# A change to a kernel

A Trainium2 kernel in raw Bass. Each change is traced through the code before it is run; then its result is given, and at the end why.

## The inputs

From the reference program:

~~~python
D_MODEL = 1024
BATCH = 1
SEQ = 512
DEPTH = 2
GRID_W = 64
CTX_LEN = 256
N_MIXERS = 4
GROUP_W = D_MODEL // N_MIXERS
MIX_W = N_MIXERS * GROUP_W
HEAD_DIM = 64
N_FOURIER = GROUP_W // HEAD_DIM
N_DIFF = GROUP_W // HEAD_DIM
DIFF_QK = HEAD_DIM // 2
DIFF_V = HEAD_DIM
N_NA = GROUP_W // HEAD_DIM
NA_KH_MAX = 8
NA_KW = 16
N_GMLP = GROUP_W // HEAD_DIM
CHUNK = 128
D_FF = 2816
CONV_W = 3
ROPE_BASE = 10000.0
Q_BLOCK = 128
EPS = 1e-6
IN_W = GROUP_W + 3 * GROUP_W + 3 * GROUP_W + 2 * GROUP_W
A_HEADS = 8
A_KV_HEADS = 2
A_HEAD_DIM = 64
A_WIDTH = A_HEADS * A_HEAD_DIM
IDX_HEADS = 8
IDX_DIM = 32
TOPK_MAX = 256
ROPE_THETA = 500000.0
ROPE_FRACTION = 4
SC_WIDTH = 512
SC_CONV = 3
RW_HEADS = 8
RW_HEAD_DIM = 64
RW_WIDTH = RW_HEADS * RW_HEAD_DIM
RW_W_LORA = 64
RW_A_LORA = 64
RW_G_LORA = 128
RW_IN = 3 * RW_WIDTH + RW_W_LORA + RW_A_LORA + RW_G_LORA
RW_GN_EPS = 64e-5
N_BRANCH = 3
BRANCH_WIDTH = 512
FFN_CONV = 3
RMS_EPS = 1e-6
POS_OFFSET_MAX = 4096
N_IN = sum(IN_SIZES)
def setup_inputs(seed=0):
    out = dict(first_inputs(seed))
    for name, value in second_inputs(seed + 1).items():
        if name != "x":
            out[name + "_2"] = value
    return out
def setup_inputs(seed=0):
    import zlib
    import numpy as np
    out = dict(_drawn_inputs(seed))
    spreads = {}
    factors = {'g_mix': 4.42,
     'g_ffn': 3.213,
     'diff_qn': 8.0,
     'diff_kn': 8.0,
     'diff_subln': 19.977,
     'na_qn': 8.0,
     'na_kn': 8.0,
     'na_rpb': 44.782,
     'gmlp_norm': 7.207,
     'gmlp_b': 7.324,
     'ffn_conv_b': 3.436,
     'b_gate_2': 7.65,
     'rw_k_k_2': 197.639,
     'rw_ln_w_2': 40.448,
     'rw_ln_b_2': 36.51,
     'norm_ffn_2': 13.396,
     'norm_final_2': 23.195,
     'norm_mix_2': 2.927,
     'rw_r_k_2': 3.626}
    for name, (base, spread) in spreads.items():
        noise = np.random.default_rng([zlib.crc32(name.encode()), seed]).standard_normal(out[name].shape)
        drawn = base * np.exp(spread * noise) if base else spread * noise
        out[name] = jnp.asarray(drawn.astype(out[name].dtype))
    for name, factor in factors.items():
        out[name] = (out[name] * factor).astype(out[name].dtype)
    return out
~~~

## The kernel

This version passes the check below. Parts that the changes do not touch are left out, as marked.

~~~python
from contextlib import ExitStack
import math
import numpy as np
import concourse.bass as bass
from concourse import mybir
F32 = mybir.dt.float32
F32R = mybir.dt.float32r
I32 = mybir.dt.int32
ALU = mybir.AluOpType
ACT = mybir.ActivationFunctionType
AX = mybir.AxisListType.X
MUL, ADD, SUB, MAXO, MINO = ALU.mult, ALU.add, ALU.subtract, ALU.max, ALU.min
P = 128
TL, TC = 512, 256
NEG = -1.0e30
# ... lines 16 to 39 left out
def constant_columns():
    cd, sd = dft(64, 0.125)
    parts = {"ident": np.eye(P, dtype=np.float32), "b32": block_ones(32, 1 / 32), "b64": block_ones(64, 1 / 64),
# ... lines 43 to 48 left out
        parts[name] = m
# ... lines 50 to 55 left out
    parts["win"] = np.tile(np.where(win, 0.0, -NEG).astype(np.float32), (2, 1))
# ... lines 57 to 59 left out
    parts["cos1"] = np.tile(np.cos(ang).T.astype(np.float32), (8, 1))
    parts["sin1"] = np.tile(np.sin(ang).T.astype(np.float32), (8, 1))
    for name, period, half in (("invA", 64, 8), ("invI", 32, 4)):
        inv = (np.float32(500000.0) ** (-np.arange(half, dtype=np.float32) * np.float32(2.0) / np.float32(2 * half)))
# ... lines 64 to 67 left out
        parts[name] = col
# ... lines 69 to 79 left out
    at, cols = {}, 0
    for k, v in parts.items():
        at[k] = (cols, v.shape[1])
# ... lines 83 to 105 left out
    def up(self, *point):
        self.count += 1
        assert self.value.setdefault(point, self.count) == self.count, point
        return self.sem, 1
    def at(self, *point):
        return self.sem, self.value[point] if Counting.over else self.value.get(point, 0)
# ... lines 112 to 118 left out
    def wait_ge(self, *pairs):
        for sem, value in pairs:
            if self.seen.get(sem.name, 0) < value:
                self.seen[sem.name] = value
                self.e.wait_ge(sem, value)
def program(nc, d):
    ctx = ExitStack()
    with ctx:
# ... lines 127 to 129 left out
        def signal(name):
            signals[name] = Signal(sem(name))
            return signals[name]
# ... lines 133 to 144 left out
        adab = sb("adab", [P, 2, 1024])
# ... lines 146 to 148 left out
        _, WH, WL = overlay(("hole_w", [P, 4096 + AR], F32), ("WH", [P, 3, 1024], F32R), ("WL", [P, 3, 1024], F32R))
# ... lines 150 to 159 left out
        def C(name):
            a, n = CONST_AT[name]
            return cst[:, a:a + n]
# ... lines 163 to 166 left out
        def bank(i):
            return ps[:, i, :]
# ... lines 169 to 178 left out
        ada_in = [sem(f"ada{i}") for i in range(2)]
# ... lines 180 to 199 left out
        sum_mm, mod_mm, lin_mm, stat_mm, rot_mm, qk_mm, turn_mm, pv_mm, loc_mm, sub_mm, fed = (
            signal(n) for n in ("sum_mm", "mod_mm", "lin_mm", "stat_mm", "rot_mm", "qk_mm", "turn_mm", "pv_mm", "loc_mm",
                                "sub_mm", "fed"))
        idx_mm, rw_mm = signal("idx_mm"), signal("rw_mm")
        silu_a, mod_a, sq_a, norm_a, h_a, lin_a, head_a, loc_a, soft_a, wt_a, pv_a, sub_a, whi_a, split_a, ffn_a, rope_a, idx_a, rw_a, gate_a = (
            signal(n) for n in ("silu_a", "mod_a", "sq_a", "norm_a", "h_a", "lin_a", "head_a", "loc_a", "soft_a", "wt_a", "pv_a", "sub_a",
                                "whi_a", "split_a", "ffn_a", "rope_a", "idx_a", "rw_a", "gate_a"))
# ... lines 207 to 214 stand in the diff
                for g in list(flight):
                    if next(g, None) is None:
                        flight.remove(g)
                if u is not None and next(u, None) is not None:
                    flight.append(u)
# ... lines 220 to 239 left out
        def gpsimd_squares(e, w, tag, k, segs, buf, nbuf, *ready):
            for i, (x, _, n, _) in enumerate(segs):
                if not square_by_act(k, i):
# ... lines 243 to 246 left out
                    e.tensor_tensor(buf(s)[:, 0:n], x[:, k, :], x[:, k, :], MUL).then_inc(*sq_g.up(tag, k, i))
        def tensor_squares(e, w, tag, k, segs, buf, *ready):
            for i, (x, _, n, _) in enumerate(segs):
                w.wait_ge((sq_a if square_by_act(k, i) else sq_g).at(tag, k, i), *ready)
                e.matmul(bank(6 + i)[:, 0:n], C("ones"), buf(k * len(segs) + i)[:, 0:n], start=k == 0,
                         stop=k == 7).then_inc(*sum_mm.up(tag, k, i))
        def scalar_inverse_root(e, w, tag, segs, r, *ready):
            for i, (_, _, n, _) in enumerate(segs):
                w.wait_ge(sum_mm.at(tag, 7, len(segs) - 1), *ready)
                e.activation(r(i)[:, 0:n], bank(6 + i)[:, 0:n], ACT.Ln, bias=C("e6")).then_inc(*norm_a.up("ln", tag, i))
# ... lines 257 to 262 stand in the diff
            e.dma_start(XL[:, :, :], d["xT"]).then_inc(in_x, 16)
            e.dma_start(XC[:, :, :], d["ctxT"]).then_inc(in_ctx, 16)
            e.dma_start(small[:, 0:16], d["cond"]).then_inc(in_cond, 16)
            e.dma_start(lamv, d["lam"]).then_inc(in_lam, 16)
            e.dma_start(bsr, d["gmlp_bs"]).then_inc(in_lam, 16)
            for i in range(8):
                load(e, w, ("ada", 0, i), d["wada"][0, i], 2048, [(mod_mm, (0, i, "part"))])
# ... lines 270 to 273 left out
        def tensor_mod_parts(e, w, li, i, pr, *free):
            w.wait_ge(silu_a.at(), silu_g.at(), *free)
            for b in range(2):
# ... lines 277 to 283 left out
                mm.then_inc(*mod_mm.up(li, i + b, "part"))
        def scalar_mod(e, w, li, i, pr):
            w.wait_ge(mod_mm.at(li, i, "part"), mod_mm.at(li, i + 1, "part"))
            if (li, i) >= (0, 4):
                w.wait_ge(mod_mm.at(li - (i < 4), i - 4 if i >= 4 else i + 20))
            e.activation(modp[:, i // 2 % 2, :], pr, ACT.Copy).then_inc(*mod_a.up(li, i))
        def tensor_mod_sum(e, w, li, i, pr, *free):
            w.wait_ge(mod_a.at(li, i), (in_const, 16), *free)
            for j in range(4):
                mm = e.matmul(pr[:, 2 * j:2 * j + 2], modp[:, i // 2 % 2, 128 * j:128 * j + 128], C("sel"), start=True, stop=True)
            mm.then_inc(*mod_mm.up(li, i))
        def vector_mod(e, w, li, i, pr):
            MOD, GM, GF = mods(li)
            w.wait_ge(mod_mm.at(li, i), (in_vec, 16))
# ... lines 298 to 304 stand in the diff
                e.scalar_tensor_tensor(out=dst, in0=src, scalar=1.0, in1=gb, op0=ADD, op1=MUL).then_inc(*mod_v.up(li, g))
        def tensor_start(e, w):
            for k in range(8):
                tensor_squares(e, w, (0, "mix"), k, segs_of(0), sq_buf0, (in_const, 16))
            for m in range(5):
                if m < 4:
                    tensor_mod_parts(e, w, 0, 2 * m, bank(m % 2), *([mod_a.at(0, 2 * m - 4)] if m >= 2 else []))
                if m:
                    tensor_mod_sum(e, w, 0, 2 * m - 2, bank(2 + m % 2), *([mod_v.at(0, 2 * m - 6)] if m >= 3 else []))
        def scalar_start(e, w):
            w.wait_ge((in_cond, 16))
            w.wait_ge(silu_g.at())
# ... lines 317 to 322 left out
        def gpsimd_start(e, w):
            e.memset(silp[:, :, :], 0.0).then_inc(*silu_g.up())
# ... lines 325 to 333 left out
        def vector_mix_norm(e, w, l):
# ... lines 335 to 340 left out
            for k in range(8):
                w.wait_ge(norm_a.at("inv", (l, "mix"), 0))
# ... lines 343 to 347 left out
            e.tensor_tensor(tiny[:, 84:85], tiny[:, 83:84], tiny[:, 82:83], SUB).then_inc(*lam_v.up(l, "diff"))
            w.wait_ge(lam_v.at(l, "diff"))
# ... lines 350 to 355 left out
        def gpsimd_mix_norm(e, w, l):
            for k in range(8):
                w.wait_ge(norm_a.at("inv", (l, "mix"), 1))
# ... lines 359 to 361 left out
                e.tensor_tensor(u, XC[:, k, :], tmp1(1)[:, 0:256], MUL).then_inc(*u_g.up((l, "mix"), k, 1))
        def scalar_mix_norm(e, w, l):
            MOD, GM, _ = mods(l)
            scalar_inverse_root(e, w, (l, "mix"), mix_segs(l), tmp1, *mix_x_ready(l))
            w.wait_ge(lam_v.at(l, "dot"))
            e.activation(tiny[:, 82:84], tiny[:, 80:82], ACT.Exp).then_inc(*norm_a.up("lam", l))
            w.wait_ge(mod_v.at(l, "g_mix"))
            for k in range(8):
                for i, (_, h, n, s) in enumerate(mix_segs(l)):
                    w.wait_ge((u_g if i else u_v).at((l, "mix"), k, i))
# ... lines 372 to 402 left out
        def h_read(l):
            p, u = len(proj_units(l)) - 1, proj_units(l)[-1]
            return lin_mm.at(l, p, u[3][-1])
# ... lines 406 to 413 left out
        def tensor_project(e, w, l):
# ... lines 415 to 422 left out
            def unit(p, kind, gi, j, parts):
# ... lines 424 to 450 left out
                sq, pr, ones = tmp1(2 + p % 3), two(2), C("b32" if kind[0] == "d" else "b64")
# ... lines 452 to 492 left out
        def scalar_project(e, w, l):
            turns = proj_turns(l)
            def unit(p, kind, gi, j, parts):
# ... lines 496 to 504 left out
                if kind == "u":
                    w.wait_ge(lin_mm.at(l, p, 0))
                    e.activation(PF[:, c, 0:n], two(turns.index((p, 0)) % 2)[:, 0:n], ACT.Gelu_apprx_tanh).then_inc(*lin_a.up(l, p, 0))
                    return
                sq = tmp1(2 + p % 3)[:, 0:n]
                w.wait_ge(lin_v.at(l, p))
                e.activation(sq, PF[:, c, 0:n], ACT.Square).then_inc(*head_a.up("sq", l, p))
# ... lines 512 to 514 left out
                e.activation(sq, two(2)[:, 0:n], ACT.Ln, bias=C("e6")).then_inc(*head_a.up("ln", l, p))
                w.wait_ge(head_a.at("ln", l, p))
                e.activation(sq, sq, ACT.Exp, scale=-0.5).then_inc(*head_a.up("inv", l, p))
            pipeline([unit(p, *u) for p, u in enumerate(proj_units(l))])
            table(e, EXP)
        def gpsimd_project(e, w, l):
            def unit(p, kind, gi, j, parts):
# ... lines 522 to 529 left out
                e.tensor_tensor(x, x, C("cos1"), MUL).then_inc(*rot_g.up(l, p))
# ... lines 531 to 533 left out
            e.tensor_tensor(TB2, C("win").rearrange("p (o x) -> p o x", o=1).to_broadcast([P, 60, 64]), TB2, SUB).then_inc(*tb_g.up(l))
# ... lines 535 to 540 left out
        DIAG = [hcf[:, 1536 + 128 * i:1664 + 128 * i] for i in range(2)]
        def att_units(l):
            qts = [(i, "lat") for i in range(4)] + ([(i, "ctx") for i in range(2)] if l == 0 else [])
            groups = [(jt, *q) for jt in range(2) for q in qts]
            out = []
            for g in range(len(groups) + 1):
                if g < len(groups):
                    out += [(groups[g][0], "diff", hh, *groups[g][1:]) for hh in range(2)]
                if g:
                    out.append((groups[g - 1][0], "na", None, *groups[g - 1][1:]))
            return out
# ... lines 552 to 557 left out
        def turns_of(l, u, a):
            jt, sort, hh, qi, kind = att_units(l)[u]
# ... lines 560 to 567 left out
        def turned_out(l, u):
            return [turn_mm.at(l, u, a, bk) for a in range(2) for _, bk in turns_of(l, u, a)]
        def has_values(l, u):
            return att_units(l)[u][2] != 0
        def weights_to(l, u, a):
            jt, sort, hh, qi, kind = att_units(l)[u]
            before = [x for x in range(u) if att_units(l)[x][1] == sort and has_values(l, x)]
            return WT[sort][a if hh is None else hh], [pv_mm.at(l, before[-1])] if before else []
        def values_before(l, u):
            return max((x for x in range(u) if has_values(l, x)), default=None)
        def last_turned(l):
            u = len(att_units(l)) - 1
            return [turned(l, u, a, bk) for a in range(2) for _, bk in turns_of(l, u, a)]
        def beside_items(l):
            tts = list(range(6 if l == 0 else 4))
            out = [("stat", tts[i:i + 4]) for i in range(0, len(tts), 4)]
            out += [("gm", f, c) for f in range(2) for c in ([(0, 4), (4, 6)] if l == 0 else [(0, 4)])]
            for p in range(2 if l == 0 else 1):
                for f in range(2):
                    for x in ("fc", "fs"):
# ... lines 588 to 594 stand in the diff
                return mod_a.at(it[1], it[2])
            if it[0] == "sum":
                return mod_v.at(it[1], it[2])
            if it[0] == "sqs":
                return sub_a.at(l, it[1], it[2], "ln")
            return loc_a.at(l, *it) if it[0] == "fc" else loc_v.at(l, *it, "out")
        def last_diff(l, j):
# ... lines 602 to 615 stand in the diff
            return Y[:, j, 512 * p:768 if p else 512], adab[:, j - 2, 512 * p:768 if p else 512]
        def sync_attend(e, w, l):
            few = (0, 1, 2)
            load(e, w, ("ws", l), d["gmlp_wsT"][l], 512, [(loc_mm, (l, "gm", 1, (4, 6) if l == 0 else (0, 4)))], slots=few)
            load(e, w, ("fc", l, 0), d["four_l"][0], 2048, [(loc_mm, (l, "fc", 0, 1))], slots=few)
# ... lines 621 to 627 stand in the diff
        def tensor_attend(e, w, l):
            units = att_units(l)
            plan = beside_plan(l)
            bank7 = [it for its in plan for it in its if it[0] in ON_BANK7]
            def scores(u):
                jt, sort, hh, qi, kind = units[u]
                qc = qi * 128 + (512 if kind == "ctx" else 0)
                kcols = [(0, 512), (512, 768)] if kind == "lat" else [(512, 768)]
                kq, kk = ("dq", "dk") if sort == "diff" else ("nq", "nk")
# ... lines 637 to 639 left out
                else:
                    w.wait_ge(h_read(l), proj_taken(l, *proj_turns(l)[-2]), proj_taken(l, *proj_turns(l)[-1]))
                n = 0
                for c, d_ in kcols:
                    for a in range(2):
                        r = slice(64 * hh + 32 * a, 64 * hh + 32 * a + 32) if sort == "diff" else slice(64 * a, 64 * a + 64)
                        mm = e.matmul(two(a)[:, n:n + d_ - c], PF[r, BASE[kq] + jt, qc:qc + 128], PF[r, BASE[kk] + jt, c:d_],
                                      start=True, stop=True)
                        if d_ == 768:
                            mm.then_inc(*qk_mm.up(l, u, a))
                    n += d_ - c
# ... lines 651 to 657 stand in the diff
                        if sort == "diff":
                            mm = e.matmul(out, src, DIAG[u % 2], start=True, stop=True)
                        else:
                            mm = e.transpose(out, src, C("ident"))
                    mm.then_inc(*turn_mm.up(l, u, a, bk))
            def values(u):
                jt, sort, hh, qi, kind = units[u]
                if not has_values(l, u):
                    return
                vb, vk, col = ([0, 1, 2, 3, 4, 5] if kind == "lat" else [4, 5]), *(("dv", 256) if sort == "diff" else ("nv", 512))
                for x in (u - 1, u) if sort == "diff" else (u,):
                    w.wait_ge(*(turned(l, x, a, bk) for a in range(2) for _, bk in turns_of(l, x, a)))
                before = values_before(l, u)
                w.wait_ge(rot_v.at(l, unit_of(l, "dk", 1), "sin") if before is None else pv_a.at(l, before))
# ... lines 672 to 689 left out
            def free7(it):
                x = bank7.index(it)
                w.wait_ge(beside_taken(l, bank7[x - 1]) if x else norm_a.at("inv", (l, "mix"), len(segs_of(0)) - 1))
            def item(it):
                pr = bank(7)
                if it[0] == "half":
                    free7(it[1:])
                    four_part(*it[1:], (0, 1))
                if it[0] not in ON_BANK7:
                    return
                free7(it)
                if it[0] == "parts":
                    tensor_mod_parts(e, w, it[1], it[2], pr)
                elif it[0] == "sum":
                    tensor_mod_sum(e, w, it[1], it[2], pr)
                elif it[0] == "sqs":
                    w.wait_ge(sub_a.at(l, *it[1:], "sq"))
                    buf = sub_part(*it[1:])[1]
                    e.matmul(pr[:, 0:buf.shape[1]], C("b64"), buf, start=True, stop=True).then_inc(*sub_mm.up(l, *it[1:]))
                elif it[0] == "gm":
                    _, f, (a, b) = it
                    wt = ring_buf(("ws", l), 512)
                    w.wait_ge(landed(("ws", l)))
                    for g in (2 * f, 2 * f + 1):
                        for t in range(a, b):
                            w.wait_ge(loc_v.at(l, "v", t))
                            r0 = g % 2 * 64
                            mm = e.matmul(pr[r0:r0 + 64, (t - a) * 128:(t - a) * 128 + 128], PT[:, t, 768 + g * 64:768 + g * 64 + 64],
                                          wt[:, g * 128:g * 128 + 128], start=True, stop=True)
                    mm.then_inc(*loc_mm.up(l, *it))
                elif it[0] == "fp":
                    _, part, f = it
                    n = four(l, part)[1]
                    w.wait_ge(loc_a.at(l, "fc", part, f), loc_v.at(l, "fs", part, f, "out"))
                    e.matmul(pr[:, 0:n], C("cd"), LB[:, 0:n], start=True, stop=False)
                    e.matmul(pr[:, 0:n], C("sd"), LB[:, 512:512 + n], start=False, stop=True).then_inc(*loc_mm.up(l, *it))
                else:
                    four_part(*it, (2, 3) if it[1] == 0 else (0, 1)).then_inc(*loc_mm.up(l, *it))
            n = len(units)
# ... lines 729 to 742 stand in the diff
        def vector_attend(e, w, l):
            units = att_units(l)
            plan = beside_plan(l)
            nlam = tiny[:, 85:86]
            def weights(u):
                jt, sort, hh, qi, kind = units[u]
                least, total, inv, factor = soft_stat(u)
                n = 768 if kind == "lat" else 256
                w.wait_ge(soft_a.at(l, u, "exp", 0), soft_a.at(l, u, "exp", 1))
                e.reciprocal(inv, total).then_inc(*soft_v.up(l, u, "inv"))
# ... lines 753 to 764 stand in the diff
                if u >= 2:
                    w.wait_ge(*turned_out(l, u - 2))
                e.tensor_tensor(E[u % 2][a][:, 0:512].rearrange("p (y x) -> p y x", x=64), two(a)[:, 0:512].rearrange("p (y x) -> p y x", x=64),
                                TB[:, 2 * jt + a, 7 - 2 * qi:15 - 2 * qi, :], ADD).then_inc(*soft_v.up(l, u, "bias", a))
            def least_of(u, a):
                n = 768 if units[u][4] == "lat" else 256
                if biased(units[u]):
                    w.wait_ge(soft_v.at(l, u, "bias", a), soft_a.at(l, u, "ctx", a))
# ... lines 773 to 776 left out
                e.tensor_reduce(soft_stat(u)[0][:, a:a + 1], src, AX, MINO).then_inc(*soft_v.up(l, u, "least", a))
            def take(u, a):
                for blocks, bk in turns_of(l, u, a):
                    if bk == 4:
                        dst, free = weights_to(l, u, a)
                        w.wait_ge(turn_mm.at(l, u, a, bk), *free)
                        c = blocks[0] * 128
                        e.tensor_copy(dst[:, c:c + len(blocks) * 128], bank(bk)[:, 0:len(blocks) * 128]).then_inc(*wt_v.up(l, u, a))
            def item(it):
                if it[0] == "stat":
                    for t in it[1]:
                        w.wait_ge(loc_g.at(l, t))
                        e.tensor_reduce(rs[:, t, :], LB[:, 256 * (t % 4):256 * (t % 4) + 256].rearrange("p (g c) -> p g c", g=4), AX,
                                        ADD).then_inc(*loc_v.up(l, "sum", t))
                    a, b = it[1][0], it[1][-1] + 1
                    w.wait_ge(loc_v.at(l, "sum", b - 1))
                    e.tensor_scalar(rs[:, a:b, :], rs[:, a:b, :], 1 / 64, None, MUL).then_inc(*loc_v.up(l, "mean", a))
                    for t in it[1]:
                        v3 = PT[:, t, 768:1024].rearrange("p (g c) -> p g c", g=4)
                        w.wait_ge(loc_a.at(l, "inv", a))
# ... lines 797 to 801 left out
                if it[0] == "root":
                    y, buf = sub_part(*it[1:])
                    w.wait_ge(sub_a.at(l, *it[1:], "inv"), lam_v.at(l, "subl"))
                    e.scalar_tensor_tensor(out=y, in0=y, scalar=tiny[:, 86:87], in1=buf, op0=MUL, op1=MUL).then_inc(*sub_v.up(l, *it[1:]))
# ... lines 806 to 819 left out
                op, part, f = it
                _, n, c0 = four(l, part)
# ... lines 822 to 825 left out
            n = len(units)
            for s in range(len(plan)):
                if 1 <= s <= n:
                    weights(s - 1)
                if s < n and biased(units[s]):
                    bias(s, 0)
# ... lines 832 to 845 stand in the diff
            def scaled(u):
                least, total, inv, _ = soft_stat(u)
                n = 768 if units[u][4] == "lat" else 256
                if units[u][1] == "na":
                    w.wait_ge(soft_v.at(l, u, "inv"))
                    for a in range(2):
                        x = E[u % 2][a][:, 0:n]
                        w.wait_ge(soft_a.at(l, u, "exp", a))
                        e.activation(x, x, ACT.Copy, scale=inv[:, a:a + 1]).then_inc(*soft_a.up(l, u, "w", a))
            def context(u):
                if u >= 2:
                    w.wait_ge(*turned_out(l, u - 2))
                for a in range(2) if biased(units[u]) else ():
                    w.wait_ge(qk_mm.at(l, u, a))
                    e.activation(E[u % 2][a][:, 512:768], two(a)[:, 512:768], ACT.Copy).then_inc(*soft_a.up(l, u, "ctx", a))
            def exponential(u, a):
                least, total, _, _ = soft_stat(u)
                n = 768 if units[u][4] == "lat" else 256
                x = E[u % 2][a][:, 0:n]
                w.wait_ge(soft_v.at(l, u, "least", a))
                if biased(units[u]):
                    w.wait_ge(soft_a.at(l, u, "ctx", a))
                e.activation(x, x if biased(units[u]) else two(a)[:, 0:n], ACT.Exp, bias=least[:, a:a + 1], scale=-1.0,
                             accum_out=total[:, a:a + 1]).then_inc(*soft_a.up(l, u, "exp", a))
            def take(u, a):
                for blocks, bk in turns_of(l, u, a):
                    if bk == 5:
                        dst, free = weights_to(l, u, a)
                        w.wait_ge(turn_mm.at(l, u, a, bk), *free)
                        c = blocks[0] * 128
                        e.activation(dst[:, c:c + len(blocks) * 128], bank(bk)[:, 0:len(blocks) * 128], ACT.Copy).then_inc(*wt_a.up(l, u, a))
            def mixed(u):
                jt, sort, hh, qi, kind = units[u]
                if has_values(l, u):
                    qc = qi * 128 + (512 if kind == "ctx" else 0)
                    w.wait_ge(pv_mm.at(l, u))
                    e.activation(Y[:, (2 if sort == "diff" else 4) + jt, qc:qc + 128], bank(6)[:, 0:128], ACT.Copy).then_inc(*pv_a.up(l, u))
            def item(it):
                if it[0] == "stat":
                    a, b = it[1][0], it[1][-1] + 1
                    w.wait_ge(loc_v.at(l, "mean", a))
                    e.activation(rs[:, a:b, :], rs[:, a:b, :], ACT.Ln, bias=C("e6")).then_inc(*loc_a.up(l, "ln", a))
                    w.wait_ge(loc_a.at(l, "ln", a))
                    e.activation(rs[:, a:b, :], rs[:, a:b, :], ACT.Exp, scale=-0.5).then_inc(*loc_a.up(l, "inv", a))
                elif it[0] == "sq":
                    y, buf = sub_part(*it[1:])
                    w.wait_ge(pv_a.at(l, last_diff(l, it[1])))
                    e.activation(buf, y, ACT.Square).then_inc(*sub_a.up(l, *it[1:], "sq"))
                elif it[0] == "root":
                    buf = sub_part(*it[1:])[1]
                    w.wait_ge(sub_mm.at(l, *it[1:]))
                    e.activation(buf, bank(7)[:, 0:buf.shape[1]], ACT.Ln, bias=C("e6")).then_inc(*sub_a.up(l, *it[1:], "ln"))
                    w.wait_ge(sub_a.at(l, *it[1:], "ln"))
                    e.activation(buf, buf, ACT.Exp, scale=-0.5).then_inc(*sub_a.up(l, *it[1:], "inv"))
                elif it[0] == "parts":
                    scalar_mod(e, w, it[1], it[2], bank(7))
                elif it[0] == "fc":
                    n = four(l, it[1])[1]
                    w.wait_ge(loc_mm.at(l, *it))
                    e.activation(LB[:, 0:n], bank(7)[:, 0:n], ACT.Copy).then_inc(*loc_a.up(l, *it))
            n = len(units)
            for s in range(len(plan)):
# ... lines 908 to 910 left out
                    context(s)
                    exponential(s, 0)
                if 1 <= s <= n and units[s - 1][1] == "na":
# ... lines 914 to 927 stand in the diff
                            if t >= 4:
                                w.wait_ge(loc_v.at(l, "sum", t - 4))
                            v = PT[:, t, 768:1024]
                            w.wait_ge(pt_ready(l, "gv", t), pf_ready(l, "nk", 1))
                            e.tensor_tensor(LB[:, 256 * (t % 4):256 * (t % 4) + 256], v, v, MUL).then_inc(*loc_g.up(l, t))
# ... lines 933 to 938 left out
        def feed_jobs(L):
# ... lines 940 to 955 left out
            for c, (a, b) in enumerate(ch):
                jobs.append((wup[a], 2048, halves, 8))
# ... lines 958 to 963 left out
        def low_by_vector(n):
            return n < 3 or n % 3 == 0
        def low_ready(L, n):
# ... lines 967 to 976 stand in the diff
            for i in (3, 4):
                ring_state[i, "until"] = [(fed, (L, len(VIEWS[L]) - 1))]
            for j, (src, n, views, _) in enumerate(JOBS[L]):
                until = []
# ... lines 981 to 990 stand in the diff
        feed_after = {L: [] for L in range(4)}
        def weights_of(L, n):
            j, view, K = VIEWS[L][n]
# ... lines 994 to 1013 left out
        def gpsimd_feed(e, w, L, n):
            if n < len(VIEWS[L]) and not low_by_vector(n):
                view, wh, wl = weights_of(L, n)
                w.wait_ge(landed(("fed", L, VIEWS[L][n][0])), whi_a.at(L, n))
                e.tensor_tensor(wl, view, wh.bitcast(F32), SUB).then_inc(*wlo_g.up(L, n))
        def tensor_fed(e, w, L, n, out, pieces, ready, order=None):
# ... lines 1020 to 1059 left out
                    tensor_squares(e, w, (l, "ffn"), jj - 1, segs, sq_buf_y, pv_a.at(l, last), sub_a.at(l, 3, 1 - l, "ln"))
            tensor_squares(e, w, (l, "ffn"), 7, segs, sq_buf_y)
# ... lines 1062 to 1115 left out
        def vector_ffn_norm(e, w, L):
            FHn, FLn = f_tiles(L)
            def plain(k):
# ... lines 1119 to 1123 left out
                    e.tensor_tensor(u, XL[:, k, :], f_root(L, 0)[:, 0:512], MUL).then_inc(*u_v.up((L, "ffn"), k, 0))
                else:
                    e.scalar_tensor_tensor(out=u, in0=XL[:, k, :], scalar=vc("norm_ffn_2", 8 * (L - 2) + k), in1=f_root(L, 0)[:, 0:512],
                                           op0=MUL, op1=MUL).then_inc(*u_v.up((L, "ffn"), k, 0))
            def parts(k):
                for i, (_, c, m, _) in enumerate(segs_of(L)):
                    u = f_plain(L, k)[:, c:c + m]
                    if L < 2:
                        w.wait_ge(h_a.at((L, "ffn"), k, i))
# ... lines 1133 to 1141 left out
        def scalar_ffn_norm(e, w, L):
            FHn, FLn = f_tiles(L)
            scalar_inverse_root(e, w, (L, "ffn"), segs_of(L), lambda i: f_root(L, i))
            if L < 2:
                MOD, _, GF = mods(L)
                w.wait_ge(mod_v.at(L, "g_ffn"))
            for k in range(8):
                for i, (_, c, m, s) in enumerate(segs_of(L)):
                    u = f_plain(L, k)[:, c:c + m]
                    w.wait_ge((u_g if i else u_v).at((L, "ffn"), k, i))
                    if L < 2:
                        e.activation(u, u, ACT.Identity, scale=GF[:, k, s:s + 1], bias=MOD[:, 24 + k, s:s + 1]).then_inc(*h_a.up((L, "ffn"), k, i))
                    else:
                        e.activation(FHn[:, k, c:c + m], u, ACT.Copy).then_inc(*split_a.up(L, "fh", k, i))
        def gpsimd_ffn_norm(e, w, L):
            FHn, FLn = f_tiles(L)
            def plain(k):
                if L == 0:
                    w.wait_ge(norm_a.at("inv", (0, "ffn"), 1))
                    if k >= 4:
                        w.wait_ge(*f_split(0, k - 4))
                    e.tensor_tensor(f_plain(0, k)[:, 512:768], XC[:, k, :], f_root(0, 1)[:, 0:256], MUL).then_inc(*u_g.up((0, "ffn"), k, 1))
            def parts(k):
                for i, (_, c, m, _) in enumerate(segs_of(L)):
                    if not f_low_by_vector(k):
                        w.wait_ge((split_v if L < 2 else split_a).at(L, "fh", k, i))
                        e.tensor_tensor(FLn[:, k, c:c + m], f_plain(L, k)[:, c:c + m], FHn[:, k, c:c + m].bitcast(F32),
                                        SUB).then_inc(*split_g.up(L, "fl", k, i))
# ... lines 1170 to 1202 left out
        def view_of(L, what, x, y):
            return next(n for a, b, n in ffn_steps(L) if (a, b) == (what, x)) + y
# ... lines 1205 to 1214 left out
            return [fed.at(L, view_of(L, "down", c, 7))]
        def z_slot(L, i, j):
            return fbuf(L, (2 * i + j) % 6)
        def sq_buf_f(L):
# ... lines 1219 to 1249 stand in the diff
            def free(what, x, y):
                t = TURN[L][what, x, y]
                w.wait_ge(ffn_taken(L, *turns[t - 3]) if t >= 3 else res_v.at(L, "out", 7, len(segs_of(L)) - 1))
            for what, x, n in ffn_steps(L):
                if what == "up":
# ... lines 1255 to 1258 left out
                        tensor_fed(e, w, L, n + j, ffn_psum(L, "up", x, j),
                                   lambda k: [(FHn[:, k, c:c + m], FLn[:, k, c:c + m], c) for c, m in cols_of(L)], lambda k: f_split(L, k))
# ... lines 1261 to 1269 left out
                        tensor_squares(e, w, tag, jj - 1, segs, sq_buf_f(L), norm_a.at("inv", (L, "ffn"), len(segs) - 1))
# ... lines 1271 to 1273 left out
        def scalar_ffn(e, w, L, beside):
# ... lines 1275 to 1277 left out
            for what, x, n in ffn_steps(L):
# ... lines 1279 to 1284 left out
                for j in range(2):
# ... lines 1286 to 1290 left out
                    if x >= 3:
                        w.wait_ge(ffn_v.at(L, "low", x - 3), ffn_g.at(L, x - 3))
# ... lines 1293 to 1302 left out
                w.wait_ge(ffn_g.at(L, x), *act_free(L, x))
# ... lines 1304 to 1735 left out
        at, bt, kt, rt = (cells(512 * i) for i in range(11, 15))
# ... lines 1737 to 2080 left out
                e.tensor_scalar(TSQ, front_bank("sq"), 64.0, 1e-24, MUL, MAXO).then_inc(*rw_v.up(L, pp, "sq"))
# ... lines 2082 to 2088 left out
                e.scalar_tensor_tensor(out=at, in0=KN, scalar=-1.0, in1=TLP, op0=MUL, op1=MUL).then_inc(*rw_v.up(L, pp, "at"))
# ... lines 2090 to 2180 left out
                e.tensor_tensor(TSQ, KN, KN, MUL).then_inc(*rw_g.up(L, pp, "sq"))
# ... lines 2182 to 2231 left out
                    tensor_squares(e, w, (L, "ffn"), jj - 1, segs_of(L), gate_buf)
            tensor_squares(e, w, (L, "ffn"), 7, segs_of(L), gate_buf)
# ... lines 2234 to 2476 left out
    out["wada"] = both(lambda l: tiles(f["w_ada"][l], 256))
# ... lines 2478 to 2516 left out
~~~

## The check

Each version is built for the chip and then run in the instruction-level simulator with its race detector on. The run must end, and the outputs must be finite and agree with the reference within bounds. A version can fail by a data race, a semaphore race, a deadlock, NaN or inf, wrong values, a read of memory that it has not written, or a refusal by the build. The simulator fills memory that was never written with NaN and refuses most reads of bytes that still belong to an earlier tile.

## Change 1, to the kernel above

~~~diff
--- before.py
+++ after.py
@@ -207,8 +207,8 @@
         mod_v, lam_v, u_v, lin_v, head_v, rot_v, loc_v, soft_v, wt_v, sub_v, wlo_v, split_v, res_v, ffn_v, rope_v, idx_v, rw_v, gate_v = (
             signal(n) for n in ("mod_v", "lam_v", "u_v", "lin_v", "head_v", "rot_v", "loc_v", "soft_v", "wt_v", "sub_v",
                                 "wlo_v", "split_v", "res_v", "ffn_v", "rope_v", "idx_v", "rw_v", "gate_v"))
-        silu_g, sq_g, u_g, rot_g, qm_g, tb_g, loc_g, wlo_g, split_g, ffn_g, rw_g, gate_g = (
-            signal(n) for n in ("silu_g", "sq_g", "u_g", "rot_g", "qm_g", "tb_g", "loc_g", "wlo_g", "split_g", "ffn_g", "rw_g", "gate_g"))
+        silu_g, sq_g, u_g, rot_g, qm_g, tb_g, loc_g, wlo_g, split_g, ffn_g, rw_g, gate_g, diag_g = (
+            signal(n) for n in ("silu_g", "sq_g", "u_g", "rot_g", "qm_g", "tb_g", "loc_g", "wlo_g", "split_g", "ffn_g", "rw_g", "gate_g", "diag_g"))
         def pipeline(units, beside=None):
             flight = []
             for u in [*units] + [None] * 8:
@@ -257,6 +257,7 @@
             for i, (_, _, n, _) in enumerate(segs):
                 w.wait_ge(norm_a.at("ln", tag, i))
                 e.activation(r(i)[:, 0:n], r(i)[:, 0:n], ACT.Exp, scale=-0.5).then_inc(*norm_a.up("inv", tag, i))
+        MODS_LATER = 20
         def sync_start(e, w):
             e.dma_start(cst[:, :], d["const"]).then_inc(in_const, 16)
             e.dma_start(vec[:, :], d["vecs"]).then_inc(in_vec, 16)
@@ -298,7 +299,7 @@
             bb = vc("b_ada", 48 * li + 2 * i, 4).rearrange("p (j o) -> p j o", o=1).to_broadcast([P, 4, 2])
             e.tensor_tensor(MOD[:, 2 * i:2 * i + 4, :], pr[:, 0:8].rearrange("p (j s) -> p j s", s=2), bb,
                             ADD).then_inc(*mod_v.up(li, i))
-            if i in (6, 22):
+            if i in (6, 18):
                 dst, src, g = (GM, MOD[:, 8:16, :], "g_mix") if i == 6 else (GF, MOD[:, 32:40, :], "g_ffn")
                 gb = vc(g, 8 * li, 8).rearrange("p (j o) -> p j o", o=1).to_broadcast([P, 8, 2])
                 w.wait_ge(mod_v.at(li, i))
@@ -588,7 +589,7 @@
                         out += ([("half", x, p, f)] if p == 0 else []) + [(x, p, f)]
                     out.append(("fp", p, f))
             if l == 0:
-                out += [(x, 0, i) for i in range(8, 24, 2) for x in ("parts", "sum")]
+                out += [(x, 0, i) for i in range(8, MODS_LATER, 2) for x in ("parts", "sum")]
             return out
         def beside_taken(l, it):
             if it[0] == "parts":
@@ -602,14 +603,17 @@
             return max(u for u, x in enumerate(att_units(l)) if x[0] == j - 2 and x[1] == "diff")
         def beside_plan(l):
             plan = [[] for _ in range(len(att_units(l)) + 8)]
-            items = beside_items(l)
-            for x, it in enumerate(items):
-                plan[x if l == 0 else 1 + x].append(it)
             for j in (2, 3):
                 for p in range(2 if l == 0 else 1):
-                    for y, what in enumerate(("sq", "sqs", "root")):
-                        at = plan[last_diff(l, j) + 3 + p + y]
-                        at.insert(0 if what == "root" else len(at), (what, j, p))
+                    x = last_diff(l, j) + 3 + p
+                    plan[x].append(("sq", j, p))
+                    plan[x + 1] += [("sqs", j, p), ("root", j, p)]
+            x = 1 - l
+            for it in beside_items(l):
+                x += 1
+                while any(other[0] == "sqs" for other in plan[x - 1]):
+                    x += 1
+                plan[x - 1].append(it)
             return plan
         ON_BANK7 = ("gm", "fc", "fs", "fp", "parts", "sum", "sqs")
         def sub_part(j, p):
@@ -621,7 +625,7 @@
             load(e, w, ("fs", l, 0), d["four_l"][1], 2048, [(loc_mm, (l, "fs", 0, 1))], slots=few)
             if l == 0:
                 load(e, w, ("fc", l, 1), d["four_c"], 1024, [(loc_mm, (l, "fs", 1, 1))], slots=few)
-                for i in range(8, 24):
+                for i in range(8, MODS_LATER):
                     load(e, w, ("ada", 0, i), d["wada"][0, i], 2048, [(mod_mm, (0, i, "part"))], slots=few)
         def four(l, part):
             return ([0, 1, 2, 3], 512, 0) if part == 0 else ([4, 5], 256, 512)
@@ -651,7 +655,7 @@
             def turn(u, a):
                 jt, sort, hh, qi, kind = units[u]
                 for blocks, bk in turns_of(l, u, a):
-                    w.wait_ge(soft_v.at(l, u, "diag") if sort == "diff" else soft_a.at(l, u, "w", a))
+                    w.wait_ge(*([soft_v.at(l, u, "w"), diag_g.at(l, u)] if sort == "diff" else [soft_a.at(l, u, "w", a)]))
                     w.wait_ge(*(turned_before(l, u, a, bk) or [head_a.at("ln", l, unit_of(l, "nk", 1))]))
                     for x, b in enumerate(blocks):
                         out, src = bank(bk)[:, x * 128:x * 128 + 128], E[u % 2][a][:, b * 128:b * 128 + 128]
@@ -729,14 +733,14 @@
             for s in range(len(plan)):
                 if s < n:
                     scores(s)
+                for it in plan[s]:
+                    item(it)
                 if 1 <= s <= n:
                     turn(s - 1, 0)
                 if 2 <= s <= n + 1:
                     values(s - 2)
                 if 1 <= s <= n:
                     turn(s - 1, 1)
-                for it in plan[s]:
-                    item(it)
         def soft_stat(u):
             s = tiny[:, 96 + 8 * (u % 8):104 + 8 * (u % 8)]
             return s[:, 0:2], s[:, 2:4], s[:, 4:6], s[:, 6:7]
@@ -753,12 +757,9 @@
                 if sort == "diff":
                     w.wait_ge(soft_v.at(l, u, "inv"), lam_v.at(l, "nlam"))
                     e.tensor_scalar(factor, inv[:, 1:2], nlam, total[:, 0:1], MUL, MUL).then_inc(*soft_v.up(l, u, "factor"))
-                    if u >= 2:
-                        w.wait_ge(*turned_out(l, u - 2))
-                    e.tensor_scalar(DIAG[u % 2], C("ident"), inv[:, 0:1], None, MUL).then_inc(*soft_v.up(l, u, "diag0"))
                     w.wait_ge(soft_v.at(l, u, "factor"))
                     e.scalar_tensor_tensor(out=E[u % 2][0][:, 0:n], in0=E[u % 2][1][:, 0:n], scalar=factor, in1=E[u % 2][0][:, 0:n],
-                                           op0=MUL, op1=ADD).then_inc(*soft_v.up(l, u, "diag"))
+                                           op0=MUL, op1=ADD).then_inc(*soft_v.up(l, u, "w"))
             def bias(u, a):
                 jt, sort, hh, qi, kind = units[u]
                 w.wait_ge(qk_mm.at(l, u, a), tb_g.at(l))
@@ -832,14 +833,13 @@
                     bias(s, 1)
                 if s < n:
                     least_of(s, 0)
-                if 1 <= s <= n and units[s - 1][1] == "na":
-                    take(s - 1, 0)
-                if s < n:
                     least_of(s, 1)
                 if 1 <= s <= n:
-                    take(s - 1, 0 if units[s - 1][1] == "diff" else 1)
+                    take(s - 1, 0)
                 for it in plan[s]:
                     item(it)
+                if 1 <= s <= n:
+                    take(s - 1, 1)
         def scalar_attend(e, w, l):
             units = att_units(l)
             plan = beside_plan(l)
@@ -914,14 +914,21 @@
                     take(s - 1, 0)
                 if s < n:
                     exponential(s, 1)
-                if 1 <= s <= n:
-                    take(s - 1, 0 if units[s - 1][1] == "diff" else 1)
+                if 1 <= s <= n and units[s - 1][1] == "diff":
+                    take(s - 1, 0)
+                for it in plan[s]:
+                    item(it)
                 if 2 <= s <= n + 1:
                     mixed(s - 2)
-                for it in plan[s]:
-                    item(it)
+                if 1 <= s <= n:
+                    take(s - 1, 1)
         def gpsimd_attend(e, w, l):
-            for its in beside_plan(l):
+            units = att_units(l)
+            for s, its in enumerate(beside_plan(l)):
+                u = s - 1
+                if 0 <= u < len(units) and units[u][1] == "diff":
+                    w.wait_ge(soft_v.at(l, u, "inv"), *(turned_out(l, u - 2) if u >= 2 else [h_read(l)]))
+                    e.tensor_scalar(DIAG[u % 2], C("ident"), soft_stat(u)[2][:, 0:1], None, MUL).then_inc(*diag_g.up(l, u))
                 for it in its:
                     if it[0] == "stat":
                         for t in it[1]:
@@ -967,10 +974,10 @@
             return (wlo_v if low_by_vector(n) else wlo_g).at(L, n)
         def mods1_after(j):
             out = [] if j else [0]
-            for i in range(1, 24):
-                t = MODS1.index(("part", i - 1))
+            for x in range(1, len(MOD_PARTS)):
+                t = MODS1.index(("part", *MOD_PARTS[x - 1]))
                 if (view_of(0, "up", t // 2, t % 2) + 7) // 2 == j:
-                    out.append(i)
+                    out.append(x)
             return out
         def sync_feed(e, w, L):
             feed_after[L] = ring_state[3, "until"] + ring_state[4, "until"]
@@ -981,10 +988,11 @@
                 for v in (2 * j, 2 * j + 1):
                     until += [(whi_a, (L, v)), (wlo_v if low_by_vector(v) else wlo_g, (L, v))]
                 load(e, w, ("fed", L, j), src, n, until, slots=(0, 1, 2))
-                for i in mods1_after(j) if L == 0 else ():
-                    w.wait_ge(*([mod_mm.at(1, i - 1, "part")] if i else [sub_v.at(0, 2, 1), sub_v.at(0, 3, 1)]))
+                for x in mods1_after(j) if L == 0 else ():
+                    l, i = MOD_PARTS[x]
+                    w.wait_ge(*([mod_mm.at(*MOD_PARTS[x - 1], "part")] if x else [sub_v.at(0, 2, 1), sub_v.at(0, 3, 1)]))
                     for r in range(2):
-                        e.dma_start(adab[:, r, :], d["wada"][1, i][:, 1024 * r:1024 * r + 1024]).then_inc(ada_in[r], 16)
+                        e.dma_start(adab[:, r, :], d["wada"][l, i][:, 1024 * r:1024 * r + 1024]).then_inc(ada_in[r], 16)
                 if L in (1, 2) and j == first_up(L) // 2 + 6:
                     w.wait_ge(fed.at(L, first_up(L) + 1))
                     e.dma_start(fbuf(L, 6).bitcast(I32), d["pos"].to_broadcast([P, 512])).then_inc(in_pos, 16)
@@ -1219,31 +1227,34 @@
             return lambda s: fbuf(L, s % 6)
         def next_norm(L):
             return ((L + 1, "mix") if L < 3 else (4, "out")), segs_of(L)
-        MODS1 = [(x, i + b) for i in range(0, 24, 2) for x, b in (("part", 0), ("part", 1), ("sum", 0))]
+        MOD_LATER = [(0, i) for i in range(MODS_LATER, 24, 2)] + [(1, i) for i in range(0, 24, 2)]
+        MOD_PARTS = [(l, i + b) for l, i in MOD_LATER for b in range(2)]
+        MODS1 = [(x, l, i + b) for l, i in MOD_LATER for x, b in (("part", 0), ("part", 1), ("sum", 0))]
         def mods1(do):
-            for x, i in MODS1:
-                do(x, i)
+            for x, l, i in MODS1:
+                do(x, l, i)
                 yield 1
         def tensor_mods1(e, w):
-            def do(x, i):
+            def do(x, l, i):
                 if x == "sum":
-                    tensor_mod_sum(e, w, 1, i, bank(7))
+                    tensor_mod_sum(e, w, l, i, bank(7))
                     return
                 if i % 2 == 0:
-                    w.wait_ge(mod_v.at(1, i - 2) if i else norm_a.at("inv", (0, "ffn"), 1))
+                    before = MOD_LATER.index((l, i)) - 1
+                    w.wait_ge(mod_v.at(*MOD_LATER[before]) if before >= 0 else norm_a.at("inv", (0, "ffn"), 1))
                 w.wait_ge(silu_a.at(), silu_g.at())
                 for r in range(2):
-                    w.wait_ge((ada_in[r], 16 * (i + 1)))
+                    w.wait_ge((ada_in[r], 16 * (MOD_PARTS.index((l, i)) + 1)))
                     for q in range(4):
                         c = 256 * (i % 2)
                         mm = e.matmul(bank(7)[32 * q:32 * q + 32, c:c + 256], silp[:, 4 * r + q, :], adab[:, r, 256 * q:256 * q + 256],
                                       start=r == 0, stop=r == 1)
-                mm.then_inc(*mod_mm.up(1, i, "part"))
+                mm.then_inc(*mod_mm.up(l, i, "part"))
             return mods1(do)
         def scalar_mods1(e, w):
-            return mods1(lambda x, i: scalar_mod(e, w, 1, i - 1, bank(7)) if (x, i % 2) == ("part", 1) else None)
+            return mods1(lambda x, l, i: scalar_mod(e, w, l, i - 1, bank(7)) if (x, i % 2) == ("part", 1) else None)
         def vector_mods1(e, w):
-            return mods1(lambda x, i: vector_mod(e, w, 1, i, bank(7)) if x == "sum" else None)
+            return mods1(lambda x, l, i: vector_mod(e, w, l, i, bank(7)) if x == "sum" else None)
         def tensor_ffn(e, w, L, beside):
             FHn, FLn = f_tiles(L)
             turns, ch = ffn_turns(L), chunks_of(width(L))
~~~

### Trace

1. Hunks in order.
   - New signal `diag_g`.
   - `MODS_LATER = 20`.
   - `GF` is formed at i = 18 instead of 22.
   - `beside_items` stops at i = 18.
   - `beside_plan` is laid out anew (bank 7 order).
   - `sync_attend` loads ada 8..19.
   - `turn` waits on soft_v "w" and `diag_g`.
   - Tensor items move ahead of the turns.
   - Vector loses the DIAG write and one `turned_out` wait.
   - Vector and scalar takes and items are reordered.
   - Gpsimd writes `DIAG[u % 2]`.
   - `mods1_after`, `sync_feed`, `MODS1` and the three `*_mods1` functions carry (layer, index), with `adab`, `ada_in` and bank 7.

2. Is `GF` complete at i = 18? `vector_mod` writes `MOD[:, 2*i:2*i+4]`: i = 16 gives 32..35 and i = 18 gives 36..39. The source is `MOD[:, 32:40]`, and `mod_v.at(li, 18)` is waited just before. `scalar_ffn_norm` also reads columns 24..31, from i = 12 and 14, earlier on the same counter. Complete.

3. Plan for l = 0. There are 12 groups, so 24 diff + 12 na = 36 units and 44 slots.
   - `last_diff(0,2)` = 15: sq at 18 and 19; sqs and root at 19 and 20.
   - `last_diff(0,3)` = 33: sq at 36 and 37; sqs and root at 37 and 38.
   - Items: 2 stat + 4 gm + 10 + 6 + 12 = 34. x starts at 1, so the first goes to plan[1]. Skipping 19 and 20, the last goes to plan[36], before the sqs at 37.

   For l = 1 there are 24 units, with sqs at 13 and 25. The 13 items fill plan[0..12]. All indices fit.

4. Can an sqs fall between a `half` and its closing item, overwriting bank 7 in the middle of an accumulation? For l = 0, halves are among indices 6..15, slots 7..16. Slot 18 holds index 17, `fs (1,0)`, and slot 21 holds `fp (1,0)`. For l = 1 all halves end before slot 13. No overlap; `fp` after sqs starts its own group, and `free7` makes it wait for `sub_a ... "ln"` of (2,1).

5. Is `sq` ready, now that `mixed` stands after the items on scalar? sq (2,0) at step 18 needs `pv_a` of unit 15, raised by `mixed(15)` at step 17. For j = 3 it is unit 33 at step 35, against sq at 36. For l = 1 it is unit 9 at step 11, against 12. Each comes from an earlier step.

6. Do tensor items before the turns close a cycle?
   - Tensor step 19: sqs (2,0) waits for scalar's sq (step 18) and vector's "out" of `fs (1,0)` (step 18). Vector step 18 took `take(17,0)` first, which needs `turn(17,0)` from tensor step 18, already passed.
   - Scalar's root at 19 needs sqs of tensor step 19, issued before `turn(18,0)`. Vector's root needs scalar's "inv" of the same step, which scalar reaches after exponentials fed by `least_of(19,*)`, ahead of vector's items.
   - Stat, slot 1: gpsimd squares, vector sums and mean, scalar "ln"/"inv", vector "v". Gpsimd first needs `soft_v ... "inv"` of unit 0, raised by `weights(0)` at the start of vector step 1.
   - A sum item waits for `mod_a` from the parts item one slot earlier.
   - At the end, step 38: tensor sqs (3,1) needs sq from step 37 and "ln" of (3,0) from step 37.

   No cycle in the printed waits.

7. Takes. For na, `turn(s-1,1)` may need `take(s-1,0)`. Vector does that before items; scalar does it earlier still. `take(s-1,1)` then frees the bank for the next step. For diff, is a second take harmful? The old code turned both halves but took only a = 0, and `values` waits on every pair of `turns_of`. A nonempty a = 1 would have lacked its increment there, so it is empty. The new call does nothing.

8. DIAG on gpsimd.
   - Operands are constants, tiny and `hcf`, all SBUF, legal for that engine. Inputs: `inv` after `soft_v.at(l, u, "inv")`.
   - Overwrite: u = 5 waits for turns of 3. u = 6 waits for those of 4, a na unit, while DIAG[0] was last read by unit 2. The Trainium skill's TensorE page has matmuls complete in program order, so unit 4's count covers it.
   - u = 0 and 1 wait on `h_read(l)`, the last projection read, which follows every projection read of the aliased bytes.
   - Tensor waits for `diag_g.at(l, u)`.
   - `soft_stat` slot u % 8 gets its next inv at u + 8, after scores(u + 8), which tensor issues after the turn that waited on `diag_g`. Ordered.

9. The removed vector wait on `turned_out(u-2)` also stood before the write to `E[u % 2][0]`. Is that write still ordered after old turns? `context(u)` on scalar waits for `turned_out(u-2)` before the exponential writes that E, and `weights` waits for both "exp" increments. Ordered through scalar. The write now raises "w", which `turn` waits for.

10. Moved modulations.
   - `MOD_LATER` has 2 + 12 = 14 pairs, `MOD_PARTS` 28 entries, `MODS1` 42. The last part is at t = 40, up tile 20 of 22, in range.
   - `adab` load 0 waits for `sub_v` (0,2,1) and (0,3,1). Load x waits for `mod_mm` of part x-1. `ada_in` targets: part (0,20) 16, (0,23) 64, (1,0) 80, (1,23) 448. With one load in flight per semaphore, no stray count can meet a wait.
   - `scalar_mod(0,20)` waits for sum (0,16); (1,0) for (0,20); (1,2) for (0,22). All exist in order; modp parity alternates.
   - Bank 7: (0,20) waits for the norm inverse, (1,0) for `mod_v (0,22)`.

11. Who reads layer 0's MOD 40..47, now written at MODS1 items 2 and 5, about up tiles 1 and 2? The down-side reads and their waits are left out. Before, `g_ffn` and the own wait at 22 covered these columns; now they do not. Vector's next printed own wait is at (1,6), item 17. Whether a reader waits by name on `mod_v` is not shown, so this stays open without a visible fault.

12. After attention, squares into bank 7 wait for `sub_a.at(l, 3, 1-l, "ln")`, which is still the last reader in the new plan (slot 38, and 25 for l = 1). Closed.

13. The printed lines show no certain failure. The riskiest new access is gpsimd's DIAG write, closed by `turned_out(l, u - 2)` or `h_read(l)` and by tensor's `diag_g.at(l, u)`. The remaining doubt is the hidden gate read of step 11, which would be a race if unguarded. A pass is forecast.

Verdict before the run: it passes the check (chance of passing: 75 in 100).

### Result

The version passed the check.

## Why change 1 passed

A near version deadlocked:

~~~text
DeadlockException: Deadlock detected!
simulate(): machine quiescent with 9 timeline(s) still parked — deadlock:
  Core 0: PE waits for ACT, ACT waits for PE.
  Core 0: PE is stuck at I-2472 (EventSemaphore, just before kernel.py:708): s_loc_a (Sem136) is 7 and must be >= 8. ACT I-28441 (Activation, kernel.py:901) would add 1, but comes 1 instruction after I-28439, where ACT is stuck; 4 more instructions would add to it.
  Core 0: ACT is stuck at I-28439 (Activation, kernel.py:872): s_turn_mm (Sem122) is 40 and must be >= 42. PE I-2479 (Matmult, kernel.py:659) would add 1, but comes 5 instructions after I-2472, where PE is stuck; 167 more instructions would add to it.
[cut]
~~~

From that version to this one (the hunks that bear on the fault; 7 others are left out):

~~~diff
--- before.py
+++ after.py
@@ -603,12 +604,15 @@
         def beside_plan(l):
             plan = [[] for _ in range(len(att_units(l)) + 8)]
-            items = beside_items(l)
-            for x, it in enumerate(items):
-                plan[x if l == 0 else 1 + x].append(it)
             for j in (2, 3):
                 for p in range(2 if l == 0 else 1):
-                    for y, what in enumerate(("sq", "sqs", "root")):
-                        at = plan[last_diff(l, j) + 3 + p + y]
-                        at.insert(0 if what == "root" else len(at), (what, j, p))
+                    x = last_diff(l, j) + 3 + p
+                    plan[x].append(("sq", j, p))
+                    plan[x + 1] += [("sqs", j, p), ("root", j, p)]
+            x = 1 - l
+            for it in beside_items(l):
+                x += 1
+                while any(other[0] == "sqs" for other in plan[x - 1]):
+                    x += 1
+                plan[x - 1].append(it)
             return plan
         ON_BANK7 = ("gm", "fc", "fs", "fp", "parts", "sum", "sqs")
~~~

The easiest place to break is the tensor queue, where `for it in plan[s]: item(it)` now precedes `turn(s - 1, 0)`. A tensor item may then need another engine's item from an earlier slot only, because scalar and vector run `take(s - 1, 0)` before their own items.

The line that keeps this right is `while any(other[0] == "sqs" for other in plan[x - 1])`, which gives each bank-7 item its own slot.

The near version has the old layout. There `fc (1,1)` is index 19 of the l = 0 items and sits in slot 19, and sqs (2,0) sits at 15 + 3 + 1 = 19. `free7` makes the sqs wait for scalar's copy of that fc. `loc_a` counts four for the two stats and one for each fc, so `fc (1,1)` is the eighth: "is 7 and must be >= 8". Scalar is stuck in a take on `turn_mm`, likely that of unit 18, whose turn tensor issues only after the items.

The first kernel had the same collision and passed, because its tensor items stood after both turns. The new layout puts `fs (1,0)` in slot 18 ahead of the sqs, and scalar's root needs only the sqs matmul, issued before the turns. The rule comes from the code's in-order queues and waits; the message confirms the cycle.

On a chip. No chip run of this version is shown, and a pass in the simulator leaves that open.

The trace in hindsight. The forecast was right. Steps 3 and 6 decided it: step 3 recounted the slots, and step 6 ran slots 19 and 38 with the items ahead of the turns. The trace did not say outright that two bank-7 items in one slot would deadlock, but its slot 19 check covers exactly that place. Step 7 inferred the contents of `turns_of` from the old waits, since those lines are left out. Step 11 rested on left-out readers of MOD 40..47; the pass shows no race there under the checker and settles nothing more.

To carry over. When work is moved ahead of an instruction that another engine awaits before its own share of that work, check slot by slot that no two items in one slot need a hand-back through that engine, here two users of bank 7.
